# A change to a kernel

A Trainium2 kernel in raw Bass. Each change is traced through the code before it is run; then its result is given, and at the end why.

## The inputs

From the reference program:

~~~python
D_MODEL = 1024
BATCH = 1
SEQ = 256
DEPTH = 2
DEC_BATCH = 8
DEC_SEQ = 8
PAST_LEN = 2048
PAGE_SIZE = 128
N_A_LAYERS = DEPTH // 2
N_B_LAYERS = DEPTH - N_A_LAYERS
FFN_DIM = 2816
GDN_HEADS = 8
GDN_DK = 128
GDN_DV = 128
GDN_QK_DIM = GDN_HEADS * GDN_DK
GDN_V_DIM = GDN_HEADS * GDN_DV
GDN_CONV_DIM = 2 * GDN_QK_DIM + GDN_V_DIM
GDN_IN_DIM = GDN_CONV_DIM + GDN_V_DIM + 2 * GDN_HEADS
CONV_W = 4
GDN_CHUNK = 64
MLA_HEADS = 8
Q_LORA = 512
KV_LORA = 256
NOPE_DIM = 128
ROPE_DIM = 64
V_HEAD_DIM = 128
QK_HEAD_DIM = NOPE_DIM + ROPE_DIM
ROPE_THETA = 10000.0
Q_BLOCK = 128
EPS = 1e-6
kernel_name = "yoco_gdn_mla_macaron_decode_step"
~~~

The reference program's inputs, by name, type and shape:

~~~text
x_prompt: float32 [1, 256, 1024]
x_sample: float32 [8, 8, 1024]
state_gdn: float32 [1, 8, 8, 128, 128]
state_conv: float32 [1, 8, 3, 3072]
cache_ckv: float32 [160, 128, 256]
cache_kpe: float32 [160, 128, 64]
page_table: int32 [8, 16]
norm_pre: float32 [2, 3, 1024]
norm_post: float32 [2, 3, 1024]
ffn_in: float32 [2, 2, 1024, 5632]
ffn_out: float32 [2, 2, 2816, 1024]
gdn_w_in: float32 [1, 1024, 4112]
gdn_conv_w: float32 [1, 4, 3072]
gdn_dt_bias: float32 [1, 8]
gdn_a_log: float32 [1, 8]
gdn_norm: float32 [1, 128]
gdn_w_out: float32 [1, 1024, 1024]
mla_kvin_norm: float32 [1024]
mla_w_dkv: float32 [1024, 320]
mla_kv_norm: float32 [256]
mla_w_uk: float32 [256, 1024]
mla_w_uv: float32 [256, 1024]
mla_w_dq: float32 [1, 1024, 512]
mla_q_norm: float32 [1, 512]
mla_w_uq: float32 [1, 512, 1536]
mla_w_o: float32 [1, 1024, 1024]
~~~

## The kernel

This version passes the check below. Parts that the changes do not touch are left out, as marked.

~~~python
from contextlib import ExitStack
import numpy as np
import concourse.bass as bass
from concourse import mybir
from concourse.alu_op_type import AluOpType as ALU
ACT = mybir.ActivationFunctionType
AX = mybir.AxisListType
F32 = mybir.dt.float32
F32R = mybir.dt.float32r
I32 = mybir.dt.int32
P = 128
D_MODEL, SEQ, DEC_B, DEC_S = 1024, 256, 8, 8
FFN_DIM, HEADS, CONV_W = 2816, 8, 4
PAST, PAGE, KV_LORA, ROPE, NOPE, Q_LORA = 2048, 128, 256, 64, 128, 512
# ... lines 15 to 18 left out
CHUNK = 16 * P
# ... lines 20 to 22 left out
SEQ_PAGES = PAST // PAGE
# ... lines 24 to 27 left out
PARTS = [("ffn0", HT + HT // 2), ("gates", 1), ("qkv", 12), ("z", 4), ("gdn_out", 4), ("ffn1", HT + HT // 2),
         ("kv", 2), ("ffn2", HT + HT // 2), ("dq", 2), ("uq", 3), ("uk", 1), ("uv", 1), ("mla_out", 4),
         ("ffn3", HT + HT // 2)]
BASE, NCHUNK = {}, 0
for _name, _n in PARTS:
    BASE[_name] = NCHUNK
    NCHUNK += _n
CONSTS = [("ident", P), ("mask_p", P), ("mask_s", NSMP), ("level", NLEV * P), ("reset", TOK),
# ... lines 36 to 46 left out
def constants():
# ... lines 48 to 51 left out
    put("ident", np.eye(P, dtype=np.float32))
    put("mask_p", (j <= i).astype(np.float32))
    js, is_ = np.arange(NSMP)[:, None], np.arange(NSMP)[None, :]
    same = js // DEC_S == is_ // DEC_S
# ... lines 56 to 84 left out
def build(nc, io):
    ctx = ExitStack()
    with ctx:
        def sb(name, shape, dt=F32, where=ctx):
            return where.enter_context(nc.sbuf_tensor(name, shape, dt))
        def sem(name):
            return ctx.enter_context(nc.semaphore(name))
        raw = [sb(f"raw{i}", [P, CHUNK]) for i in range(2)]
# ... lines 93 to 112 left out
        ctok = sb("ctok", [P, 3, KV_LORA])
        pages = sb("pages", [1, NPAGES], I32)
        ident = con[:, 0:P]
# ... lines 116 to 131 left out
        AW = 27672
# ... lines 133 to 138 left out
        marena = sb("marena", [P, AW - H2 - 2 * 2 * HEADS * TOK], F32, s3)
# ... lines 140 to 142 left out
        bank = [psum[:, i, :] for i in range(8)]
# ... lines 144 to 147 left out
        raw_landed = [sem(f"raw_landed{i}") for i in range(2)]
        hi_ready, lo_ready, chunk_done = sem("hi_ready"), sem("lo_ready"), sem("chunk_done")
        con_landed, x_landed, ones_set = sem("con_landed"), sem("x_landed"), sem("ones_set")
        halfpost_set = sem("halfpost_set")
        y_done, y_copied, y_squared, y_summed = sem("y_done"), sem("y_copied"), sem("y_squared"), sem("y_summed")
        stat_done, ln_done, rpost_ready, rpre_ready = sem("stat_done"), sem("ln_done"), sem("rpost_ready"), sem("rpre_ready")
        y_scaled, y_copied_act = sem("y_scaled"), sem("y_copied_act")
        x_ready, x_squared, x_summed = sem("x_ready"), sem("x_squared"), sem("x_summed")
        h_hi_ready, h_lo_ready = sem("h_hi_ready"), sem("h_lo_ready")
        g_ready, u_ready, e_ready, d_ready = sem("g_ready"), sem("u_ready"), sem("e_ready"), sem("d_ready")
        rd_ready, gu_ready, hid_ready = sem("rd_ready"), sem("gu_ready"), sem("hid_ready")
        hid_hi_ready, hid_lo_ready = sem("hid_hi_ready"), sem("hid_lo_ready")
        out_done = sem("out_done")
        def load_chunk(sp, c0, pair=0):
            c = c0 + 2 * pair
            if c0 >= 2:
                sp.wait_ge(lo_ready, c - 1)
            sp.dma_start(raw[c0 % 2][:, :], io["wts"][bass.ds(c, 1), :, :].rearrange("a p n -> p (a n)")) \
              .then_inc(raw_landed[c0 % 2], 16)
        def split_hi(act, c0, pair=0):
# ... lines 168 to 172 left out
            act.activation(w_hi[c0 % 2][:, :], raw[c0 % 2][:, :], ACT.Copy).then_inc(hi_ready, 1)
        def split_lo(eng, c0, pair=0):
            if isinstance(pair, int) and c0 + 2 * pair >= NCHUNK:
                return
            eng.wait_ge(hi_ready, c0 + 2 * pair + 1)
            eng.wait_ge(lo_ready, c0 + 2 * pair)
            eng.tensor_tensor(w_lo[c0 % 2][:, :], raw[c0 % 2][:, :], w_hi[c0 % 2][:, :].bitcast(F32),
                              ALU.subtract).then_inc(lo_ready, 1)
        def wtile(w, c0, t, n=P):
            return w[c0 % 2][:, t * P:t * P + n]
        def dense_in(pe, c0, pair, N, K, outs, src_hi, src_lo):
            pe.wait_ge(hi_ready, c0 + 2 * pair + 1)
            for n in range(N):
# ... lines 186 to 188 left out
                if n == 0:
                    pe.wait_ge(lo_ready, c0 + 2 * pair + 1)
# ... lines 191 to 193 left out
        def dense_pair(pe, c0, outs0, outs1, first, stat_q):
            pe.wait_ge(hi_ready, c0 + 1)
            pe.wait_ge(lo_ready, c0 + 1)
# ... lines 197 to 219 left out
            pe.wait_ge(lo_ready, c0 + 2)
# ... lines 221 to 224 left out
        def dense_out(pe, c0, pair, srcs, start, stop, done_sem=None, taken=None):
            pe.wait_ge(hi_ready, c0 + 2 * pair + 1)
            pe.wait_ge(lo_ready, c0 + 2 * pair + 1)
            for m in range(KT):
# ... lines 229 to 231 left out
                for kk, (s_hi, s_lo) in enumerate(srcs):
                    pe.matmul(o, wtile(w_hi, c0, 2 * m + kk), s_hi, start=(start and kk == 0), stop=False)
                    pe.matmul(o, wtile(w_hi, c0, 2 * m + kk), s_lo, start=False, stop=False)
# ... lines 235 to 255 left out
        def post_dve_sum(dve, s, gcol, c1=None):
# ... lines 257 to 274 left out
            if c1 is not None:
                dve.wait_ge(raw_landed[c1 % 2], 16 * (c1 // 2 + 1))
                dve.wait_ge(chunk_done, c1 - 1)
                dve.tensor_copy(w_hi[c1 % 2][:, :], raw[c1 % 2][:, :]).then_inc(hi_ready, 1)
# ... lines 279 to 369 left out
        def ffn_pe(pe, f, stat_q=None, late=None):
# ... lines 371 to 391 left out
            def down(c0, k, pair=0, **kw):
                srcs = [(hid_hi[:, bass.ds(k + q, 1), :].rearrange("p a t -> p (a t)"),
                         hid_lo[:, bass.ds(k + q, 1), :].rearrange("p a t -> p (a t)")) for q in range(2)]
# ... lines 395 to 405 left out
        def ffn_act(act, f):
            c = BASE[f"ffn{f}"]
            def tile(i, c0, t, pair=0, j=0):
# ... lines 409 to 416 left out
                act.activation(hid_hi[:, bass.ds(t, 1), :].rearrange("p a t -> p (a t)"), f_h[i][:, :], ACT.Copy) \
# ... lines 418 to 428 left out
        def ffn_dve(dve, f):
            c = BASE[f"ffn{f}"]
            def tile(i, c0, t, pair=0):
# ... lines 432 to 439 left out
                one = lambda a: a[:, bass.ds(t, 1), :].rearrange("p a t -> p (a t)")
# ... lines 441 to 521 left out
        s0_landed, gate_copied = sem("s0_landed"), sem("gate_copied")
        gate_act, gate_dve, cols_t, cols_ready = sem("gate_act"), sem("gate_dve"), sem("cols_t"), sem("cols_ready")
        pre_ready, conv_first, conv_step, conv_exp = sem("pre_ready"), sem("conv_first"), sem("conv_step"), sem("conv_exp")
        silu_step, sig_ready, qkv_ready, pad_ready = sem("silu_step"), sem("sig_ready"), sem("qkv_ready"), sem("pad_ready")
        QK0 = 8
        zr_ready, z_ready = sem("zr_ready"), sem("z_ready")
        packed, pack_out = sem("packed"), sem("pack_out")
        qk_sq, qk_summed, qk_r, factor_wide, qk_normed = sem("qk_sq"), sem("qk_summed"), sem("qk_r"), sem("factor_wide"), sem("qk_normed")
        gr_done, eg_ready, dt_diff, dt_exp, dt_ready = sem("gr_done"), sem("eg_ready"), sem("dt_diff"), sem("dt_exp"), sem("dt_ready")
        kb_ready, lkqk_done, ltqt_ready = sem("kb_ready"), sem("lkqk_done"), sem("ltqt_ready")
        tk_done, tk_ready, qg_ready = sem("tk_done"), sem("tk_ready"), sem("qg_ready")
        lm_ready, x_done, x_taken, pq_ready = sem("lm_ready"), sem("x_done"), sem("x_taken"), sem("pq_ready")
        d_done, q_done, q_taken = sem("d_done"), sem("q_done"), sem("q_taken")
        e_pe, e_act, e_dve = sem("e_pe"), sem("e_act"), sem("e_dve")
        vx_ready, su_done, s0_decayed, s0_ready = sem("vx_ready"), sem("su_done"), sem("s0_decayed"), sem("s0_ready")
        st_out, sp_out = sem("st_out"), sem("sp_out")
        o_sq, o_r, o_step = sem("o_sq"), sem("o_r"), sem("o_step")
        ss_out, oh_ready, ol_ready = sem("ss_out"), sem("oh_ready"), sem("ol_ready")
        def gdn_in_pe(pe):
# ... lines 541 to 554 left out
            for k, r in enumerate([b_row, row(6), row(7), g_row]):
                for u, (t0, n) in enumerate(UT):
                    last = pe.matmul(bank[5][0:n, (k * 3 + u) * 8:(k * 3 + u) * 8 + 8], r[:, t0:t0 + n],
                                     ident[0:HEADS, 0:HEADS], start=True, stop=True)
# ... lines 559 to 566 left out
        def gdn_in_act(act):
# ... lines 568 to 587 left out
            def chunk(i, t, c0, pair):
                for n in range(2):
                    act.wait_ge(pre_ready, 2 * (t + n + 1))
                    act.wait_ge(qkv_ready, 2 * (t + n) + 2)
                    one = pre[:, bass.ds(t + n, 1), 0:CONVN].rearrange("p a n -> p (a n)")
                    w0 = par[:, bass.ds(POFF["conv"] + CONV_W * (t + n), 1)]
# ... lines 594 to 611 left out
        def gdn_in_dve(dve):
# ... lines 613 to 647 left out
            def front(i, t, c0, pair=0):
                dve.wait_ge(chunk_done, c0 + 2 * pair + 1)
                for n in range(2):
                    b = bank[2 * (c0 % 2) + n]
                    one = pre[:, bass.ds(t + n, 1), :].rearrange("p a n -> p (a n)")
# ... lines 653 to 657 left out
                for w in range(1, CONV_W):
                    for n in range(2):
# ... lines 660 to 663 left out
                        one = pre[:, bass.ds(t + n, 1), w:w + CONVN].rearrange("p a n -> p (a n)")
                        dve.scalar_tensor_tensor(out=cb[2 * i + n], in0=one,
                                                 scalar=par[:, bass.ds(POFF["conv"] + CONV_W * (t + n) + w, 1)],
                                                 in1=cb[2 * i + n], op0=ALU.mult, op1=ALU.add).then_inc(conv_step, 1)
            def silu(i, t):
                for n in range(2):
                    c, e = C_OFF[2 * i + n], E_OFF[2 * i + n]
                    dve.wait_ge(sig_ready, t + n + 1)
                    one = qkvz[:, bass.ds(t + n, 1), :].rearrange("p a n -> p (a n)")
# ... lines 673 to 703 left out
        def gdn_in_pool(pool):
# ... lines 705 to 714 left out
            pool.dma_start(io["conv_t"], arena[:, A_PACK:A_PACK + 24 * 27]).then_inc(pack_out, 16)
            pool.wait_ge(qkv_ready, QK0 + 48)
            pool.dma_start(at(A_PRE, G * DEC_B * P), io["s0"][0]).then_inc(s0_landed, 16)
# ... lines 718 to 721 left out
        def qk_pe(pe, z):
# ... lines 723 to 731 left out
            else:
                pe.wait_ge(qk_r, 1)
                for t in range(8 * (z - 2), 8 * (z - 2) + 8):
                    if t >= 3:
                        pe.wait_ge(qk_normed, t - 2)
                    elif t == 0:
                        pe.wait_ge(cols_ready, 2)
                    pe.matmul(bank[5 + t % 3][:, 0:TOK], ident[0:NQK, t:t + 1].to_broadcast([NQK, P]), q_row,
# ... lines 740 to 761 left out
        def core_pe(pe, g):
# ... lines 763 to 776 left out
            for i in range(G):
                pick = ident[0:HEADS, G * g + i:G * g + i + 1].to_broadcast([HEADS, P])
# ... lines 779 to 791 left out
            for u, (t0, n) in enumerate(UT):
                if u > 0:
                    pe.wait_ge(ltqt_ready, 6 * g + 2 * u)
                for i in range(G):
                    pe.transpose(bank[TKB[u][0]][0:n, i * P:(i + 1) * P], k(i, u), ident)
                for i in range(G):
                    last = pe.transpose(bank[TKB[u][1]][0:n, i * P:(i + 1) * P], v(i, u), ident)
# ... lines 799 to 807 left out
            def transpose_p(lv, u):
                n = UT[u][1]
                pe.wait_ge(pq_ready, pq_at(g, lv, u))
                for i in range(G):
                    last = pe.transpose(ebank(u)[:, i * n:(i + 1) * n], U(PM, i, u), ident[0:n, 0:n])
                last.then_inc(q_done, 1)
            for lv in range(NLEV + 1):
                for u in range(3):
                    n = UT[u][1]
                    if (lv, u) in SI:
# ... lines 818 to 820 left out
                        for i in range(G):
                            rhs = ident[0:n, 0:n] if lv == 0 else U(PM, i, u)
# ... lines 823 to 874 left out
            for i in range(G):
                last = pe.transpose(bank[7][0:NSMP, i * P:(i + 1) * P], VNT[:, i, :], ident)
# ... lines 877 to 890 left out
            for i in range(G):
# ... lines 892 to 897 left out
                if i == 2:
                    pe.wait_ge(o_r, g + 1)
                    pe.wait_ge(e_dve, NE_DVE * g + 6)
                    for n in range(G):
                        pe.matmul(bank[OWB[n]][:, 0:TOK], ident[0:G, n:n + 1].to_broadcast([G, P]), o_row,
# ... lines 903 to 910 left out
        def core_act(act, g):
# ... lines 912 to 919 left out
            for lv in range(1, NLEV + 1):
                for u in range(3):
                    t0, n = UT[u]
                    if (lv, u) in XI:
                        act.wait_ge(x_done, NST * g + SI[(lv, u)] + 1)
                        src = bank[3 * u][:, 0:512] if u < 2 else bank[6][0:NSMP, 0:G * NSMP]
                        act.activation(XM[0:n, :, t0:t0 + n], src.rearrange("p (h n) -> p h n", h=G), ACT.Copy) \
                           .then_inc(x_taken, 1)
                    if (lv - 1, u) in XI:
                        act.wait_ge(q_done, len(XS) * g + XI[(lv - 1, u)] + 1)
                        src = bank[3 * u + 2][:, 0:512] if u < 2 else bank[7][0:NSMP, G * NSMP:2 * G * NSMP]
                        act.activation(QM[0:n, :, t0:t0 + n], src.rearrange("p (h n) -> p h n", h=G), ACT.Copy) \
# ... lines 932 to 934 left out
            act.activation(NW1, e(0, P), ACT.Copy).then_inc(e_act, 1)
            act.wait_ge(e_pe, NE_PE * g + 3)
            act.activation(NQ(g)[:, :, 0, :], e(2, NSMP), ACT.Copy).then_inc(e_act, 1)
            act.wait_ge(e_pe, NE_PE * g + 4)
            act.activation(S1, e(3, P), ACT.Copy).then_inc(e_act, 1)
            act.wait_ge(e_pe, NE_PE * g + 6)
            act.activation(VNT, bank[6][:, :].rearrange("p (h w n) -> p h w n", h=G, w=2)[:, :, 0, :], ACT.Copy) \
# ... lines 942 to 980 left out
        def core_dve2(dve, g):
            for lv, u in STEPS:
# ... lines 983 to 987 left out
                if lv == 0:
                    idb = ident[0:n, 0:n].unsqueeze(1).to_broadcast([n, G, n])
# ... lines 990 to 1061 left out
        def core_pool(pool, g):
# ... lines 1063 to 1083 left out
            pool.dma_start(io["sgp"][g], at(G * P, G * P)).then_inc(sp_out, 16)
            pool.wait_ge(s0_ready, 2 * G * (g + 1))
            pool.dma_start(io["sgs"][g], at(A_PRE, G * DEC_B * P)).then_inc(ss_out, 16)
            if g + 1 < NG:
                pool.wait_ge(ss_out, 16 * (g + 1))
                pool.dma_start(at(A_PRE, G * DEC_B * P), io["s0"][g + 1]).then_inc(s0_landed, 16)
# ... lines 1090 to 1092 left out
        def gout_act(act):
# ... lines 1094 to 1096 left out
            for h in range(HEADS):
                act.activation(h_hi[:, h, :], y[:, h, :], ACT.Copy).then_inc(oh_ready, 1)
# ... lines 1099 to 1109 left out
        kv_taken, kv_sq, kv_sum, latent_r, kv_step, kv_rot, kv_ready = (sem(n) for n in (
            "kv_taken", "kv_sq", "kv_sum", "latent_r", "kv_step", "kv_rot", "kv_ready"))
        kv_out = sem("kv_out")
# ... lines 1113 to 1125 left out
        def kv_act(act):
# ... lines 1127 to 1136 left out
            rsqrt_act(act, bank[4][:, 0:TOK], STATS["ckv"], r_post[:, :], 1 / KV_LORA, latent_r)
# ... lines 1138 to 1154 left out
            for ct in range(2):
                dve.scalar_tensor_tensor(out=ckvT[:, ct, :], in0=ckvT[:, ct, :], scalar=pp("kvn", ct), in1=r_post[:, :],
                                         op0=ALU.mult, op1=ALU.mult).then_inc(kv_ready, 1)
            dve.wait_ge(kv_rot, 1)
            dve.tensor_tensor(kp_s, bank[5][0:ROPE, 0:TOK], cc("sin", TOK, ROPE), ALU.mult).then_inc(kv_step, 1)
            dve.wait_ge(kv_step, 2)
            dve.tensor_tensor(kpeT[:, :], kp_c, kp_s, ALU.add).then_inc(kv_ready, 1)
        def kv_pool(pool):
            pool.wait_ge(kv_ready, 3)
            pool.dma_start(io["ckv_t"], ckvT[:, :, :]).then_inc(kv_out, 16)
            pool.dma_start(io["kpe_t"], kpeT[:, :]).then_inc(kv_out, 16)
        NP = DEC_B // 2
        QP = 4
        NQT = SEQ_PAGES // QP
        NUN = NP * NQT
        HP = PAGE // 2
        PGW = 2 * P + HP
        UW = QP * 2 * PGW
        CW_ = QP * 2 * 2 * P
        NTS = 3
        qlat = marena[:, 0:16 * TOK].rearrange("p (c h t) -> p c h t", c=2, h=HEADS)
        o_ = 16 * TOK
        uoff = [h_plain[:, 0:UW], h_plain[:, UW:2 * UW], marena[:, o_:o_ + UW]]
# ... lines 1178 to 1184 stand in the diff
        RQ, RT = (BASE["uk"] + 1) % 2, BASE["uk"] % 2
        qpk = raw[RT][:, 0:3 * NP * P].rearrange("p (c b q) -> p c b q", c=3, b=NP)
        pts = raw[RQ][:, 0:QP * P].rearrange("p (g q) -> p g q", g=QP)
        ptn = raw[RQ][0:NSMP, 512:512 + NP * P].rearrange("p (b q) -> p b q", b=NP)
        osb = raw[RQ][:, 1024:1024 + KV_LORA]
        ps_ = [yflat[:, i * 256:(i + 1) * 256] for i in range(4)]
        pt_ = [yflat[:, 1024 + i * 256:1024 + (i + 1) * 256].rearrange("p (k q) -> p k q", k=2) for i in range(2)]
        pbuf = [yflat[:, 1536 + i * 512:1536 + (i + 1) * 512] for i in range(2)]
        pst = ssx
        sn = r_post[:, 0:NP * NSMP]
        oacc = [sqx[p][:, 0:KV_LORA] for p in range(NP)]
        ust = lambda i, j: lnv[:, 8 * i + j:8 * i + j + 1]
# ... lines 1197 to 1202 stand in the diff
             "qpe_ready", "uk_done", "qlat_ready", "ctok_ready"))
        (ps_done, ps_masked, ps_max, ps_exp, ps_norm, pt_done, pt_taken, po_done, po_hi, po_lo) = (sem(n) for n in (
            "ps_done", "ps_masked", "ps_max", "ps_exp", "ps_norm", "pt_done", "pt_taken", "po_done", "po_hi", "po_lo"))
        (q_packed, n_scores, n_stat, n_exp, n_tr, n_trt, n_pv, n_acc) = (sem(n) for n in (
            "q_packed", "new_scores", "new_stat", "new_exp", "new_transposed", "new_t_taken", "new_values",
            "new_acc"))
        (s_done, s_mx, s_exp, s_alpha, s_tr, s_trt, c_tr, c_dve, c_act, pv_page, s_l, s_o, s_nrm, s_ot, s_hi, s_lo) = (
            sem(n) for n in ("scores_done", "unit_max", "numerators", "unit_alpha", "num_transposed", "num_t_taken",
                             "page_transposed", "plain_dve", "plain_act", "values_page", "denominator", "values_merged",
                             "out_normed", "out_transposed", "out_hi", "out_lo"))
        qlat0_ready = sem("qlat0_ready")
        PU = [(h, qt) for h in range(HEADS) for qt in range(2)]
        def mla_q_pe(pe):
            c = BASE["dq"]
            dense_pair(pe, c, [bank[0][:, 0:TOK], bank[1][:, 0:TOK]], [bank[2][:, 0:TOK], bank[3][:, 0:TOK]], 5 * KT, 4)
            for u, (t0, n) in enumerate(UT):
                b = bank[6] if u < 2 else bank[7]
                for ct in range(2):
                    o = (u % 2) * 256 + ct * P
                    last = pe.transpose(b[0:n, o:o + P], ckvT[:, ct, t0:t0 + n], ident)
            last.then_inc(kv_rot, 1)
            pe.wait_ge(dq_taken, 1)
            keep_busy(pe, 4, 0)
# ... lines 1226 to 1237 left out
            c = BASE["uk"]
            pe.wait_ge(hi_ready, c + 1)
            pe.wait_ge(lo_ready, c + 1)
# ... lines 1241 to 1260 left out
        def mla_q_act(act):
# ... lines 1262 to 1271 left out
            for t in range(4):
                act.wait_ge(dq_n, t + 1)
                act.activation(ol_hi[:, 8 + t, :], qd[:, t, :], ACT.Copy).then_inc(qn_hi, 1)
            c = BASE["uq"]
            for half_ in range(2):
                act.wait_ge(chunk_done, c + 1 + half_)
                for n in range(4):
                    act.activation(ol_hi[:, 4 * half_ + n, :], bank[4 * half_ + n][:, 0:TOK], ACT.Copy).then_inc(qn_hi, 1)
                split_hi(act, c + 2 + half_)
            act.wait_ge(chunk_done, c + 3)
            for n in range(4):
                act.activation(y[:, n, :], bank[n][:, 0:TOK], ACT.Copy).then_inc(qp_taken, 1)
            split_hi(act, c + 4)
            for h in range(HEADS):
                act.wait_ge(uk_done, 2 * h + 1)
                act.activation(qlat[:, 0, h, :], bank[(2 * h + 4) % 8][:, 0:TOK], ACT.Copy).then_inc(qlat0_ready, 1)
        def mla_q_dve(dve):
# ... lines 1289 to 1305 left out
            dve.tensor_copy(ctok[0:NSMP, 2, :], bank[7][0:NSMP, 0:KV_LORA]).then_inc(ctok_ready, 1)
# ... lines 1307 to 1329 left out
            for h in range(HEADS):
                if h < HEADS - 1:
                    dve.wait_ge(uk_done, 2 * h + 2)
                else:
                    dve.wait_ge(chunk_done, BASE["uk"] + 1)
# ... lines 1335 to 1337 left out
                rows = slice(ROPE * q, ROPE * q + ROPE)
                dve.wait_ge(qp_step, 4 + n + 1)
                dve.tensor_tensor(qpe[:, h, :], y[rows, 4 + n, :], y[rows, n, :], ALU.add).then_inc(qpe_ready, 1)
        S_BANK, PS_BANK, PP_BANK, PO_BANK, T_BANK, V_BANK, C_BANK = 0, 2, 3, 3, 4, 5, (6, 7)
# ... lines 1342 to 1351 left out
        def p_numerators_pe(pe, m):
# ... lines 1353 to 1356 left out
            for kt in range(qt + 1):
                last = pe.transpose(bank[PP_BANK][:, kt * P:(kt + 1) * P], ps_[m % 4][:, kt * P:(kt + 1) * P], ident)
# ... lines 1359 to 1374 left out
        def p_transposed_act(act, m):
# ... lines 1376 to 1379 left out
            act.activation(pt_[m % 2][:, 0:qt + 1, :],
                           bank[PP_BANK][:, 0:(qt + 1) * P].rearrange("p (k q) -> p k q", k=qt + 1), ACT.Copy) \
               .then_inc(pt_taken, 1)
        def p_high_act(act, m):
            h, qt = PU[m]
            act.wait_ge(po_done, m + 1)
            act.activation(ol_hi[:, 2 * h:2 * h + 2, qt * P:(qt + 1) * P],
                           bank[PO_BANK][:, 0:2 * P].rearrange("p (c q) -> p c q", c=2), ACT.Copy).then_inc(po_hi, 1)
# ... lines 1388 to 1415 left out
        def new_scores_pe(pe):
            pe.wait_ge(q_packed, 4)
            ks = slice(SEQ, TOK)
            for p in range(NP):
                o = bank[V_BANK][:, p * NSMP:(p + 1) * NSMP]
# ... lines 1421 to 1424 left out
        def new_bank(p):
            return bank[PO_BANK if p < 2 else V_BANK][:, (p % 2) * KV_LORA:(p % 2 + 1) * KV_LORA]
        def new_values_pe(pe):
            pe.wait_ge(n_exp, NP)
            for p in range(NP):
                last = pe.transpose(bank[T_BANK][0:NSMP, p * P:(p + 1) * P], sn[:, p * NSMP:(p + 1) * NSMP], ident)
# ... lines 1431 to 1442 left out
        def new_transposed_act(act):
            act.wait_ge(n_tr, 1)
            act.wait_ge(lo_ready, BASE["uk"] + 2)
            act.activation(ptn, bank[T_BANK][0:NSMP, 0:NP * P].rearrange("p (b q) -> p b q", b=NP), ACT.Copy) \
               .then_inc(n_trt, 1)
        def new_mask_dve(dve):
            dve.wait_ge(n_scores, 1)
            dve.tensor_tensor(sn, bank[V_BANK][:, 0:NP * NSMP], cc("smask", NP * NSMP), ALU.add).then_inc(n_stat, 1)
# ... lines 1451 to 1458 left out
        def scores_pe(pe, i):
            p = i // NQT
            t = slot[i % NTS]
            pe.wait_ge(aland[i % NTS], 16 * QP * (i // NTS + 1))
            pe.wait_ge(bland[i % NTS], 16 * QP * (i // NTS + 1))
            if i >= 1:
                pe.wait_ge(s_exp, i)
            else:
                pe.wait_ge(q_packed, 4)
            o = [[bank[S_BANK + f][s * NSMP:(s + 1) * NSMP, 0:QP * HP].rearrange("p (g n) -> p g n", g=QP) for f in range(2)]
                 for s in range(2)]
            for w in range(2):
                for f in range(2):
                    for s in range(2):
                        pe.matmul(o[s][f], qpk[:, w, p, s * NSMP:(s + 1) * NSMP],
                                  t[:, :, s, w * P + f * HP:w * P + (f + 1) * HP], start=(w == 0), stop=False)
            for s, f in ((0, 0), (1, 1), (0, 1), (1, 0)):
                rows = slice(f * ROPE, (f + 1) * ROPE)
                last = pe.matmul(o[s][f], qpk[rows, 2, p, s * NSMP:(s + 1) * NSMP], t[rows, :, s, 2 * P:PGW],
                                 start=False, stop=True)
            last.then_inc(s_done, 1)
        def s_banks():
            return psum[:, S_BANK:S_BANK + 2, 0:QP * HP].rearrange("p f (g n) -> p f g n", g=QP)
        def numerators_pe(pe, i):
            pe.wait_ge(s_exp, i + 1)
            pe.wait_ge(s_trt, i) if i else pe.wait_ge(n_trt, 1)
# ... lines 1485 to 1520 stand in the diff
        def attention_pe(pe):
            pe.wait_ge(qlat_ready, 2 * 5)
            keep_busy(pe, 2, 4)
            pe.wait_ge(qlat_ready, 2 * HEADS)
            pe.wait_ge(qpe_ready, HEADS)
            p_scores_pe(pe, 0)
            for n in range(NUN):
                scores_pe(pe, n)
                if n == 0:
                    new_scores_pe(pe)
# ... lines 1531 to 1543 stand in the diff
                    p_values_pe(pe, n)
                    p_scores_pe(pe, n + 1)
                if n > 0 and n % NQT == 0:
                    outputs_pe(pe, n // NQT - 1)
            numerators_pe(pe, NUN - 1)
            p_numerators_pe(pe, NU - 1)
            values_pe(pe, NUN - 1)
            p_values_pe(pe, NU - 1)
            outputs_pe(pe, NP - 1)
        def attention_act(act):
            def numerators(i):
                act.wait_ge(s_mx, 3 * (i + 1))
                if i >= 2:
                    act.wait_ge(s_tr, i - 1)
                act.activation(pbuf[i % 2].rearrange("p (g f n) -> p f g n", g=QP, f=2), s_banks(), ACT.Exp, scale=SCALE,
                               bias=ust(i, 2), accum_out=ust(i, 3)) \
                   .then_inc(s_exp, 1)
                old = ust(i - 1, 1) if i % NQT else nst(0, i // NQT)
                act.activation(ust(i, 4), old, ACT.Exp, scale=SCALE, bias=ust(i, 2)).then_inc(s_alpha, 1)
            def transposed(i):
# ... lines 1564 to 1574 stand in the diff
                for c in range(2):
                    act.activation(olv(ol_hi, p, c), obank(c), ACT.Copy).then_inc(s_hi, 1)
            pack_act(act)
            for n in range(NUN):
                if n < NU - 1:
                    p_exp_act(act, n)
                if n == 0:
                    new_exp_act(act)
                else:
                    transposed(n - 1)
# ... lines 1585 to 1592 stand in the diff
                    p_high_act(act, n)
                else:
                    p_exp_act(act, n)
                if n > 0 and n % NQT == 0:
                    high(n // NQT - 1)
            transposed(NUN - 1)
            p_transposed_act(act, NU - 1)
            p_high_act(act, NU - 1)
            high(NP - 1)
            split_hi(act, BASE["uk"] + 2)
        def olv(a, p, c):
            t0 = SEQ + 2 * DEC_S * p
            return a[:, c:2 * HEADS:2, t0:t0 + 2 * DEC_S].rearrange("p h (s t) -> p s h t", s=2)
        def obank(c):
            return bank[C_BANK[0]][:, c * P:(c + 1) * P].rearrange("p (s h t) -> p s h t", s=2, h=HEADS)
        def attention_dve(dve):
            def row_max(i):
                dve.wait_ge(s_done, i + 1)
                dve.tensor_reduce(ust(i, 0), psum[:, S_BANK:S_BANK + 2, 0:QP * HP], AX.XY, ALU.max).then_inc(s_mx, 1)
                dve.wait_ge(s_mx, 3 * i + 1)
                old = ust(i - 1, 1) if i % NQT else nst(0, i // NQT)
# ... lines 1614 to 1625 stand in the diff
                if i % NQT:
                    dve.wait_ge(s_l, i)
                old = ust(i - 1, 5) if i % NQT else nst(2, p)
                dve.scalar_tensor_tensor(out=ust(i, 5), in0=old, scalar=ust(i, 4), in1=ust(i, 3), op0=ALU.mult, op1=ALU.add) \
                   .then_inc(s_l, 1)
                dve.wait_ge(pv_page, QP * (i + 1))
                dve.wait_ge(s_o, i) if i % NQT else dve.wait_ge(n_acc, NP)
                dve.scalar_tensor_tensor(out=oacc[p], in0=oacc[p], scalar=ust(i, 4), in1=bank[V_BANK][:, 0:KV_LORA],
                                         op0=ALU.mult, op1=ALU.add).then_inc(s_o, 1)
            def norm(p):
                i = NQT * p + NQT - 1
                dve.wait_ge(s_l, i + 1)
                dve.reciprocal(ust(i, 6), ust(i, 5)).then_inc(s_nrm, 1)
                dve.wait_ge(s_nrm, 2 * p + 1)
                dve.wait_ge(s_o, i + 1)
                if p:
                    dve.wait_ge(s_ot, p)
                dve.tensor_scalar(osb, oacc[p], ust(i, 6), None, ALU.mult).then_inc(s_nrm, 1)
            def low(p):
                for c in range(2):
                    dve.wait_ge(s_hi, 2 * p + 2)
                    dve.tensor_tensor(olv(ol_lo, p, c), obank(c), olv(ol_hi, p, c).bitcast(F32), ALU.subtract).then_inc(s_lo, 1)
            pack_dve(dve)
            split_lo(dve, BASE["uk"] + 1)
            for n in range(NUN):
                p_mask_dve(dve, n)
                if n < NU - 1:
                    p_norm_dve(dve, n)
# ... lines 1654 to 1665 stand in the diff
                    p_low_dve(dve, n)
                else:
                    p_norm_dve(dve, n)
                if n > 0 and n % NQT == 0:
                    low(n // NQT - 1)
            merge(NUN - 1)
            norm(NP - 1)
            p_low_dve(dve, NU - 1)
            low(NP - 1)
            split_lo(dve, BASE["uk"] + 2)
        def qpk_dst(c):
            return qpk[:, c, :, :].rearrange("p b (s h t) -> p (b s) h t", s=2, h=HEADS)
        def qlat_smp(c):
            return qlat[:, c, :, SEQ:TOK].rearrange("p h (b t) -> p b h t", b=DEC_B)
        def qpe_smp():
            return qpe[:, :, SEQ:TOK].rearrange("p h (b t) -> p b h t", b=DEC_B)
        def pack_pool(pool):
            pool.wait_ge(lo_ready, BASE["uk"] + 1)
            pool.wait_ge(chunk_done, BASE["uk"] + 1)
            pool.wait_ge(qlat0_ready, HEADS)
            pool.tensor_copy(qpk_dst(0), qlat_smp(0)).then_inc(q_packed, 1)
        def pack_dve(dve):
            dve.wait_ge(qlat_ready, 2 * HEADS)
            dve.tensor_copy(qpk_dst(1), qlat_smp(1)).then_inc(q_packed, 1)
            dve.wait_ge(qpe_ready, HEADS)
            dve.tensor_copy(qpk_dst(2)[0:ROPE], qpe_smp()).then_inc(q_packed, 1)
        def pack_act(act):
            act.wait_ge(lo_ready, BASE["uk"] + 1)
            act.wait_ge(qpe_ready, HEADS)
            act.activation(qpk_dst(2)[ROPE:P], qpe_smp(), ACT.Copy).then_inc(q_packed, 1)
        def page_of(eng, b, n):
            return eng.value_load(pages[0:1, SEQ_PAGES * b + n:SEQ_PAGES * b + n + 1], min_val=0, max_val=io["n_phys"] - 1)
# ... lines 1698 to 1708 stand in the diff
            pe.wait_ge(lo_ready, c + 1)
            pe.wait_ge(s_lo, 2 * NP)
            pe.wait_ge(po_lo, NU)
            for h in range(HEADS):
                o = bank[h][:, 0:TOK]
                for ct in range(2):
                    t = 2 * h + ct
                    pe.matmul(o, wtile(w_hi, c, t), ol_hi[:, t, :], start=(ct == 0), stop=False)
                    pe.matmul(o, wtile(w_hi, c, t), ol_lo[:, t, :], start=False, stop=False)
                    last = pe.matmul(o, wtile(w_lo, c, t), ol_hi[:, t, :], start=False, stop=(ct == 1))
                last.then_inc(uk_done if h < HEADS - 1 else chunk_done, 1)
        def uv_act(act):
            for h in range(HEADS):
                if h < HEADS - 1:
                    act.wait_ge(uk_done, 2 * HEADS - 1 + h + 1)
                else:
                    act.wait_ge(chunk_done, BASE["uv"] + 1)
                act.activation(h_hi[:, h, :], bank[h][:, 0:TOK], ACT.Copy).then_inc(oh_ready, 1)
            split_hi(act, BASE["uv"] + 2)
        def uv_dve(dve):
            for h in range(HEADS):
                dve.wait_ge(oh_ready, HEADS + h + 1)
                dve.tensor_tensor(h_lo[:, h, :], bank[h][:, 0:TOK], h_hi[:, h, :].bitcast(F32), ALU.subtract).then_inc(ol_ready, 1)
# ... lines 1732 to 1743 left out
            post_act(act, s, c_last, gcol)
            rsqrt_act(act, bank[0][:, 0:TOK], STATS[f"post{s}"], r_post[:, :], 1 / D_MODEL, rpost_ready)
        def rpre_act(act, p):
            st = STATS[f"pre{p}"]
            rsqrt_act(act, bank[4][:, 0:TOK], st, r_pre[:, :], 1 / D_MODEL, rpre_ready)
        block = ctx.enter_context(nc.Block())
        @block.sync
        def _(sp):
            sp.dma_start(x[:, :, :], io["x_t"]).then_inc(x_landed, 16)
            sp.dma_start(par[:, :], io["params"]).then_inc(x_landed, 16)
            load_chunk(sp, 0)
            load_chunk(sp, 1)
            sp.dma_start(con[:, :], io["consts"]).then_inc(con_landed, 16)
            sp.dma_start(pages[:, :], io["page_table"]).then_inc(con_landed, 16)
            with sp.Fori(0, (BASE["uk"] - 1) // 2) as j:
                for i in range(2):
                    load_chunk(sp, 2 + i, j)
            sp.wait_ge(con_landed, 32)
            sp.wait_ge(chunk_done, BASE["dq"] + 2)
            load_pages(sp, 0, aland, 0)
            load_pages(sp, 0, aland, 1)
            load_chunk(sp, BASE["uk"] + 1)
            sp.wait_ge(qn_hi, 4)
# ... lines 1767 to 1772 stand in the diff
            sp.wait_ge(pv_page, QP * NUN)
            sp.wait_ge(s_ot, NP)
            load_chunk(sp, BASE["uk"] + 3)
            load_chunk(sp, BASE["uk"] + 4)
            c = BASE["uk"] + 5
            with sp.Fori(0, (NCHUNK - c) // 2) as j:
                for i in range(2):
                    load_chunk(sp, c + i, j)
            for m in range(0, KT, 2):
                sp.wait_ge(x_ready, 5 * KT + m + 2)
                sp.dma_start(io["y_t"][:, m:m + 2, :], x[:, m:m + 2, :]).then_inc(out_done, 16)
            sp.wait_ge(out_done, 16 * (KT // 2))
        @block.gpsimd
        def _(pool):
            pool.memset(ones[:, :], 1.0).then_inc(ones_set, 1)
            pool.memset(epsc[:, :], EPS).then_inc(ones_set, 1)
            pool.memset(onec[:, :], 1.0).then_inc(ones_set, 1)
            ffn_pool(pool, 0)
            pool.wait_ge(chunk_done, BASE["gates"])
            pool.dma_start(arena[:, A_HIST:A_HIST + 24 * DEC_B * 3], io["hist"]).then_inc(s0_landed, 16)
            gdn_in_pool(pool)
            for g in range(NG):
                core_pool(pool, g)
            ffn_pool(pool, 1)
            kv_pool(pool)
            ffn_pool(pool, 2)
            pool.wait_ge(con_landed, 32)
            pool.wait_ge(chunk_done, BASE["dq"] + 2)
            load_pages(pool, 1, bland, 0)
            load_pages(pool, 1, bland, 1)
# ... lines 1803 to 1811 stand in the diff
            pool.wait_ge(pack_out, 16)
            pool.wait_ge(kv_out, 32)
        @block.scalar
        def _(act):
            nc.scalar.preload_act_table_set("natural_log_exp_and_others")
            act.wait_ge(x_landed, 32)
            first_pre_act(act)
            act.wait_ge(ones_set, 3)
            rpre_act(act, 0)
            ffn_act(act, 0)
            stage_act(act, 0, BASE["gates"] - 1, half(0))
            pre_act(act, 1, 1, gpre(1), q=1)
            rpre_act(act, 1)
            gdn_in_act(act)
            for g in range(NG):
                core_act(act, g)
            gout_act(act)
            out_act_splits(act, "gdn_out")
            stage_act(act, 1, BASE["ffn1"] - 1, full(1))
            pre_act(act, 2, 2, gpre(2), q=2)
            rpre_act(act, 2)
            ffn_act(act, 1)
            stage_act(act, 2, BASE["kv"] - 1, half(2))
# ... lines 1835 to 1926 left out
def pack_weights(i):
# ... lines 1928 to 1941 left out
    kv[:, 0:KV_LORA + ROPE] = i["mla_w_dkv"]
# ... lines 1943 to 1947 left out
    uk = i["mla_w_uk"].reshape(2, P, HEADS, NOPE)
    out["uk"] = uk.transpose(3, 2, 0, 1).reshape(1, P, 16, P)
# ... lines 1950 to 1963 left out
    put("onorm", col(i["gdn_norm"][0]))
    put("conv", i["gdn_conv_w"][0].reshape(CONV_W, 24, P).transpose(2, 1, 0).reshape(P, -1))
    put("dt", i["gdn_dt_bias"][0][:, None])
    put("alog", i["gdn_a_log"][0][:, None])
    return out
def kernel(**inputs):
    import concourse.bacc as bacc
    from concourse.bass_utils import run_bass_kernel_spmd
    i = {k: np.asarray(v) for k, v in inputs.items()}
    feature_major = lambda a: np.ascontiguousarray(a.T.reshape(-1, P, a.shape[0]).transpose(1, 0, 2))
    xs = np.concatenate([i["x_prompt"].reshape(SEQ, D_MODEL), i["x_sample"].reshape(NSMP, D_MODEL)])
    arrays = {
        "x_t": feature_major(xs),
        "wts": pack_weights(i),
        "params": pack_params(i),
        "consts": constants(),
        "hist": i["state_conv"][0].transpose(2, 0, 1).reshape(24, P, DEC_B, 3).transpose(1, 0, 2, 3).reshape(P, -1),
        "s0": i["state_gdn"][0].reshape(DEC_B, 2, 4, P, P).transpose(1, 3, 2, 0, 4).reshape(2, P, -1),
    }
    n_phys = i["cache_ckv"].shape[0]
    cache_t = np.zeros((n_phys, P, 2 * P + PAGE // 2), np.float32)
    cache_t[:, :, 0:2 * P] = i["cache_ckv"].reshape(n_phys, PAGE, 2, P).transpose(0, 3, 2, 1).reshape(n_phys, P, 2 * P)
    for f in range(2):
# ... lines 1987 to 1992 stand in the diff
    io = {n: nc.dram_tensor(n, a.shape, mybir.dt.from_np(a.dtype), kind="ExternalInput").ap() for n, a in arrays.items()}
    io["n_phys"] = n_phys
    outs = {"ckv_t": (P, 2, TOK), "kpe_t": (ROPE, TOK), "y_t": (P, KT, TOK), "conv_t": (P, 24 * 27), "sgp": (2, P, 4 * P), "sgs": (2, P, 4 * DEC_B * P)}
    for n, shape in outs.items():
        io[n] = nc.dram_tensor(n, shape, F32, kind="ExternalOutput").ap()
    build(nc, io)
    r = run_bass_kernel_spmd(nc, [arrays], core_ids=[0]).results[0]
    y_t = r["y_t"].transpose(2, 1, 0).reshape(TOK, D_MODEL)
    conv = r["conv_t"].reshape(P, 24, 9, 3).transpose(2, 3, 1, 0).reshape(9, 3, 24 * P)
    sgp = r["sgp"].reshape(2, P, 4, P).transpose(0, 2, 1, 3).reshape(1, 1, HEADS, P, P)
    sgs = r["sgs"].reshape(2, P, 4, DEC_B, P).transpose(3, 0, 2, 1, 4).reshape(1, DEC_B, HEADS, P, P)
    ckv = r["ckv_t"].transpose(2, 1, 0).reshape(TOK, KV_LORA)
    kpe = r["kpe_t"].T
    new = lambda a: (a[:SEQ].reshape(1, SEQ, -1), a[SEQ:].reshape(DEC_B, DEC_S, -1))
    (yp, ys), (cp, cs), (kp, ks) = new(y_t), new(ckv), new(kpe)
    return yp, ys, sgp, conv[None, 0:1], cp, kp, sgs, conv[None, 1:], cs, ks
~~~

## The check

Each version is built for the chip and then run in the instruction-level simulator with its race detector on. The run must end, and the outputs must be finite and agree with the reference within bounds. A version can fail by a data race, a semaphore race, a deadlock, NaN or inf, wrong values, a read of memory that it has not written, or a refusal by the build. The simulator fills memory that was never written with NaN and refuses most reads of bytes that still belong to an earlier tile. The race detector takes semaphore waits and drains, with what follows from them, as order. Queue order serves between TensorE's matmuls and transposes, except in the row-tile case below; on another engine it does not order a compute instruction's write after an earlier compute instruction's read, whatever the distance. It also counts as data races, when nothing orders them, two engines on one PSUM bank and 32-partition quadrant, reads included; two matmuls from different row tiles of one tiling mode into one bank and quadrant; and two Pool instructions in which different Q7 cores both read or both write the same 16 partitions, the cores being counted from each operand's start partition. A wait on an engine's compute instruction covers its earlier compute instructions. Most reads of SBUF or PSUM bytes last written under another tensor's name are refused, padding included.

## Change 1, to the kernel above

~~~diff
--- before.py
+++ after.py
@@ -1178,7 +1178,10 @@
         slot = [u.rearrange("p (g s n) -> p g s n", g=QP, s=2) for u in uoff]
         qd = marena[:, o_:o_ + 4 * TOK].rearrange("p (t n) -> p t n", t=4)
         o_ += UW
-        plain = marena[:, o_:o_ + CW_].rearrange("p (g s c) -> p g s c", g=QP, s=2)
+        plain_a = marena[:, o_:o_ + CW_ // 2].rearrange("p (g c) -> p g c", g=QP)
+        plain_b = [[marena[:, o_ + CW_ // 2 + g * KV_LORA:o_ + CW_ // 2 + (g + 1) * KV_LORA] for g in range(QP)],
+                   [raw[BASE["uk"] % 2][:, 1536 + g * KV_LORA:1536 + (g + 1) * KV_LORA] for g in range(2)]
+                   + [raw[(BASE["uk"] + 1) % 2][:, 1280 + g * KV_LORA:1280 + (g + 1) * KV_LORA] for g in range(2)]]
         o_ += CW_
         qpe = marena[0:ROPE, o_:o_ + HEADS * TOK].rearrange("p (h t) -> p h t", h=HEADS)
         assert 2 * UW <= H2 and o_ + HEADS * TOK <= AW - H2 - 2 * 2 * HEADS * TOK
@@ -1197,6 +1200,8 @@
         nst = lambda j, p=0, n=1: lnv[:, 128 + 4 * j + p:128 + 4 * j + p + n]
         aland = [sem(f"aland{i}") for i in range(NTS)]
         bland = [sem(f"bland{i}") for i in range(NTS)]
+        spland = [sem(f"spland{i}") for i in range(2)]
+        ppland = [sem(f"ppland{i}") for i in range(2)]
         (dq_taken, dq_sq, dq_sum, dq_n, qn_hi, qn_lo, qp_taken, qp_rot, qp_step, qpe_ready, uk_done,
          qlat_ready, ctok_ready) = (sem(n) for n in (
              "dq_taken", "dq_sq", "dq_sum", "dq_n", "qn_hi", "qn_lo", "qp_taken", "qp_rot", "qp_step",
@@ -1485,36 +1490,32 @@
             for g in range(QP):
                 last = pe.transpose(bank[T_BANK][:, g * P:(g + 1) * P], pbuf[i % 2][:, g * P:(g + 1) * P], ident)
             last.then_inc(s_tr, 1)
-        def page_plain_pe(pe, i, g):
-            if g == 0:
-                pe.wait_ge(c_dve, 2 * i) if i else None
-                if i and i % NQT == 1 and i > NQT:
-                    pe.wait_ge(s_lo, 2 * (i // NQT))
-            elif g == 1:
-                pe.wait_ge(c_act, 2 * i) if i else None
-            elif g == 2:
-                pe.wait_ge(c_dve, 2 * i + 1)
-            else:
-                pe.wait_ge(c_act, 2 * i + 1)
-            for s in range(2):
+        def page_plain_pe(pe, i, j):
+            if i:
+                pe.wait_ge(c_act if j else c_dve, i)
+            if j == 0 and i % NQT == 1 and i > NQT:
+                pe.wait_ge(s_lo, 2 * (i // NQT))
+            for g in range(2):
                 for w in range(2):
-                    o = (2 * s + w) * P
-                    last = pe.transpose(bank[C_BANK[g % 2]][:, o:o + P], slot[i % NTS][:, g, s, w * P:(w + 1) * P], ident)
+                    o = (2 * g + w) * P
+                    last = pe.transpose(bank[C_BANK[j]][:, o:o + P], slot[i % NTS][:, 2 * j + g, 0, w * P:(w + 1) * P], ident)
             last.then_inc(c_tr, 1)
         def values_pe(pe, i):
             pe.wait_ge(s_trt, i + 1)
-            pe.wait_ge(c_dve, 2 * (i + 1))
-            pe.wait_ge(c_act, 2 * (i + 1))
+            pe.wait_ge(c_dve, i + 1)
+            pe.wait_ge(c_act, i + 1)
+            pe.wait_ge(spland[i % 2], 16 * 2 * (i // 2 + 1))
+            pe.wait_ge(ppland[i % 2], 16 * 2 * (i // 2 + 1))
             pe.wait_ge(s_o, i) if i else pe.wait_ge(n_acc, NP)
             for g in range(QP):
                 for s in range(2):
                     rows = slice(s * NSMP, (s + 1) * NSMP)
-                    last = pe.matmul(bank[V_BANK][rows, 0:KV_LORA], pts[:, g, rows], plain[:, g, s, :],
+                    last = pe.matmul(bank[V_BANK][rows, 0:KV_LORA], pts[:, g, rows], plain_b[i % 2][g] if s else plain_a[:, g, :],
                                      start=(g == 0), stop=(g == QP - 1))
                 last.then_inc(pv_page, 1)
         def outputs_pe(pe, p):
             pe.wait_ge(s_nrm, 2 * (p + 1))
-            pe.wait_ge(c_dve, min(2 * NUN, 2 * (NQT * (p + 1) + 1)))
+            pe.wait_ge(c_dve, min(NUN, NQT * (p + 1) + 1))
             for ct in range(2):
                 last = pe.transpose(bank[C_BANK[0]][:, ct * P:(ct + 1) * P], osb[:, ct * P:(ct + 1) * P], ident)
             last.then_inc(s_ot, 1)
@@ -1531,13 +1532,11 @@
                 else:
                     numerators_pe(pe, n - 1)
                 page_plain_pe(pe, n, 0)
-                page_plain_pe(pe, n, 1)
                 if n < NU - 1:
                     p_numerators_pe(pe, n)
                 if n > 0:
                     values_pe(pe, n - 1)
-                page_plain_pe(pe, n, 2)
-                page_plain_pe(pe, n, 3)
+                page_plain_pe(pe, n, 1)
                 if n == 0:
                     new_values_pe(pe)
                 if n < NU - 1:
@@ -1564,11 +1563,11 @@
                 act.wait_ge(s_tr, i + 1)
                 act.wait_ge(pv_page, QP * i) if i else act.wait_ge(lo_ready, BASE["uk"] + 2)
                 act.activation(pts, bank[T_BANK][:, :].rearrange("p (g q) -> p g q", g=QP), ACT.Copy).then_inc(s_trt, 1)
-            def copy_plain(i, g):
-                act.wait_ge(c_tr, QP * i + g + 1)
+            def copy_plain(i):
+                act.wait_ge(c_tr, 2 * i + 2)
                 if i:
-                    act.wait_ge(pv_page, QP * (i - 1) + g + 1)
-                act.activation(plain[:, g, :, :], bank[C_BANK[g % 2]][:, :].rearrange("p (s c) -> p s c", s=2), ACT.Copy) \
+                    act.wait_ge(pv_page, QP * i)
+                act.activation(plain_a[:, 2:4, :], bank[C_BANK[1]][:, :].rearrange("p (g c) -> p g c", g=2), ACT.Copy) \
                    .then_inc(c_act, 1)
             def high(p):
                 act.wait_ge(s_ot, p + 1)
@@ -1585,8 +1584,7 @@
                 numerators(n)
                 if n < NU - 1:
                     p_transposed_act(act, n)
-                copy_plain(n, 1)
-                copy_plain(n, 3)
+                copy_plain(n)
                 if n == 0:
                     new_transposed_act(act)
                 if n < NU - 1:
@@ -1614,12 +1612,11 @@
                 dve.tensor_tensor(ust(i, 1), ust(i, 0), old, ALU.max).then_inc(s_mx, 1)
                 dve.wait_ge(s_mx, 3 * i + 2)
                 dve.tensor_scalar(ust(i, 2), ust(i, 1), -SCALE, None, ALU.mult).then_inc(s_mx, 1)
-            def copy_plain(i, g):
-                dve.wait_ge(c_tr, QP * i + g + 1)
+            def copy_plain(i):
+                dve.wait_ge(c_tr, 2 * i + 1)
                 if i:
-                    dve.wait_ge(pv_page, QP * (i - 1) + g + 1)
-                dve.tensor_copy(plain[:, g, :, :], bank[C_BANK[g % 2]][:, :].rearrange("p (s c) -> p s c", s=2)) \
-                   .then_inc(c_dve, 1)
+                    dve.wait_ge(pv_page, QP * (i - 1) + 2)
+                dve.tensor_copy(plain_a[:, 0:2, :], bank[C_BANK[0]][:, :].rearrange("p (g c) -> p g c", g=2)).then_inc(c_dve, 1)
             def merge(i):
                 p = i // NQT
                 dve.wait_ge(s_alpha, i + 1)
@@ -1654,12 +1651,11 @@
                 if n == 0:
                     new_mask_dve(dve)
                 row_max(n)
-                copy_plain(n, 0)
+                copy_plain(n)
                 if n > 0:
                     merge(n - 1)
                     if n % NQT == 0:
                         norm(n // NQT - 1)
-                copy_plain(n, 2)
                 if n == 0:
                     new_acc_dve(dve)
                 if n < NU - 1:
@@ -1698,11 +1694,21 @@
         def load_pages(eng, s, land, i):
             p, q = i // NQT, i % NQT
             if i >= NTS:
-                eng.wait_ge(c_tr, QP * (i - NTS + 1))
+                eng.wait_ge(c_tr, 2 * (i - NTS + 1))
             for g in range(QP):
                 n = page_of(eng, 2 * p + s, QP * q + g)
                 eng.dma_start(slot[i % NTS][:, g, s, :], io["cache_t"][bass.ds(n, 1), :, :].rearrange("a p n -> p (a n)")) \
                    .then_inc(land[i % NTS], 16)
+        def load_plain(eng, f, land, i):
+            p, q = i // NQT, i % NQT
+            if i >= 2:
+                eng.wait_ge(pv_page, QP * (i - 1))
+            elif i == 1:
+                eng.wait_ge(lo_ready, BASE["uk"] + 1 + f)
+            for g in (2 * f, 2 * f + 1):
+                n = page_of(eng, 2 * p + 1, QP * q + g)
+                eng.dma_start(plain_b[i % 2][g], io["cache_c"][bass.ds(n, 1), :, :].rearrange("a p c -> p (a c)")) \
+                   .then_inc(land[i % 2], 16)
         def uv_pe(pe):
             c = BASE["uv"]
             pe.wait_ge(hi_ready, c + 1)
@@ -1767,6 +1773,9 @@
             sp.wait_ge(qn_lo, 4)
             for i in range(2, NUN):
                 load_pages(sp, 0, aland, i)
+                load_plain(sp, 0, spland, i - 2)
+            for i in range(NUN - 2, NUN):
+                load_plain(sp, 0, spland, i)
             sp.wait_ge(n_scores, 1)
             sp.wait_ge(s_done, NUN)
             load_chunk(sp, BASE["uk"] + 2)
@@ -1803,9 +1812,13 @@
             pool.wait_ge(qn_hi, 4)
             pool.wait_ge(qn_lo, 4)
             load_pages(pool, 1, bland, 2)
+            load_plain(pool, 1, ppland, 0)
             pack_pool(pool)
             for i in range(NTS, NUN):
                 load_pages(pool, 1, bland, i)
+                load_plain(pool, 1, ppland, i - 2)
+            for i in range(NUN - 2, NUN):
+                load_plain(pool, 1, ppland, i)
             ffn_pool(pool, 3)
             pool.wait_ge(ss_out, 16 * NG)
             pool.wait_ge(sp_out, 16 * NG)
@@ -1987,6 +2000,7 @@
         cache_t[:, f * ROPE:(f + 1) * ROPE, 2 * P:] = \
             i["cache_kpe"][:, f * (PAGE // 2):(f + 1) * (PAGE // 2), :].transpose(0, 2, 1)
     arrays["cache_t"] = cache_t
+    arrays["cache_c"] = i["cache_ckv"]
     arrays["page_table"] = i["page_table"].reshape(1, NPAGES)
     arrays = {n: np.ascontiguousarray(a) for n, a in arrays.items()}
     nc = bacc.Bacc("TRN2", target_bir_lowering=False, num_devices=1)
~~~

### Trace

1. The hunks in order.
- Hunk 1: `plain` (CW_ = 2048 columns of `marena`) becomes `plain_a` (first 1024 columns, 4 pages by 256) and `plain_b`, two buffers of four 256-column pieces. Buffer 0 is the second 1024 columns; buffer 1 is two pieces of `raw[uk%2]` from 1536 and two of `raw[(uk+1)%2]` from 1280.
- Hunk 2: new semaphores `spland[0..1]`, `ppland[0..1]`.
- Hunk 3: `page_plain_pe` transposes only s = 0, two pages per bank (banks 6 and 7), two `c_tr` per unit. `values_pe` and `outputs_pe` have new counts.
- Hunk 4: PE order, two calls in place of four.
- Hunks 5 to 8: ACT and DVE each make one `copy_plain` per unit.
- Hunk 9: `load_pages` count; new `load_plain`.
- Hunks 10, 11: SP and Pool call `load_plain`.
- Hunk 12: `cache_c`, the untransposed cache.

2. Sizes. HT is left out, but "ffn0" having `HT + HT // 2` chunks with FFN_DIM 2816 = 22·128 gives 33. Then gates is at 33, qkv 34, z 46, gdn_out 50, ffn1 54, kv 87, ffn2 89, dq 122, uq 124, uk 127, uv 128. So uk%2 = 1, RT = 1, RQ = 0. NP = 4, NQT = 4, NUN = 16, CHUNK = 2048.

3. Do the pieces overlap residents of `raw`? `qpk` is `raw[1]` 0:1536 and the pieces are 1536:2048. In `raw[0]`, `pts` is 0:512, `ptn` 512:1024, `osb` 1024:1280 and the pieces 1280:1792. All are disjoint and inside 2048.

4. First occupation of `raw` by buffer 1. `load_plain` with i = 1 runs `eng.wait_ge(lo_ready, BASE["uk"] + 1 + f)`. SP (f = 0) waits for 128, which means chunk 127 in `raw[1]` has had its low split, and `split_lo` itself waits for the high split. Pool (f = 1) waits for 129, the low split of chunk 128 in `raw[0]`. Both old readers are finished. Later odd units wait `pv_page` ≥ 4(i−1), so i = 3 waits for 8, the end of `values_pe(1)`. The start is ordered.

5. Buffer 0 for i = 0 has no wait in `load_plain`, but SP has passed `qn_lo` 4 and issued `load_pages(2)`, and Pool likewise. It lies after slot 2, and `qd` (1280 columns) lies within slot 2's 2560 columns, so there is no overlap with `qd`. What earlier scopes kept at that address is left out.

6. Landing counts. Each of SP and Pool sends two DMAs per unit, 32 per unit and parity. `values_pe` waits `16 * 2 * (i // 2 + 1)`: 32 for i = 0 and 1, 64 for i = 2, 256 for i = 15. The next pair on a semaphore is issued only after `values_pe(i)` has consumed the first pair, so the increments of two units cannot mix, and only full counts are waited for.

7. Transposes and copies. Unit 0: `c_tr` 1 then 2; DVE waits 2i+1 = 1, ACT 2. For unit 7: PE waits `c_dve` 7 and `c_act` 7; DVE waits `c_tr` 15 and `pv_page` 4·6+2 = 26, which is pages 0 and 1 of `values_pe(6)`; ACT waits 16 and 28. `plain_a[:, 0:2]` is last read by exactly those two pages. `values_pe(6)` waits `c_dve` 7 and `c_act` 7, both from copies of unit 6. Closed for WAR and RAW.

8. Bank 6 against `outputs_pe`. For p = 0, at n = 4, `c_dve` ≥ 5 means copy 4 has drained bank 6. The next transposes into it are unit 5's, and `i % NQT == 1 and i > NQT` makes them wait `s_lo` 2. For p = 3 the minimum gives 16, the last copy. The counts match.

9. Can it deadlock? SP at i = 4: `load_pages(4)` waits `c_tr` 4 (unit 1), then `load_plain(2)` waits `pv_page` 4, from `values_pe(0)` at n = 1. That needs `spland[0]` 32, already issued at i = 2. `values_pe(n-1)` sits between the two `page_plain_pe` calls of n; DVE's copy n precedes `merge(n-1)`, and values n−1 needs only `merge(n-2)`. Last trips: `load_plain(14)` waits 52, `load_plain(15)` waits 56. No cycle appears.

10. Data: `cache_c[n]` is token by feature, 128 by 256, the same rows that the transposes used to rebuild; page index and g agree with `load_pages` for s = 1. The DMA is F32 to F32 into SBUF, from SP and Pool, with no cast.

11. Release of `raw`. After the loops SP runs `sp.wait_ge(s_done, NUN)` and `load_chunk(sp, BASE["uk"] + 2)`. That chunk is 129, so it writes all 2048 columns of `raw[1]`, with only `lo_ready` ≥ 128 inside. Is `raw[1]` free at `s_done` 16? It was when it held `qpk`, since `scores_pe(15)` is its last reader. Now columns 1536:2048 also hold pages 0 and 1 of unit 15.

12. Who reads them last? `values_pe(pe, NUN - 1)` runs after the loop, well behind `scores_pe(15)`, which raises `s_done` to 16. Between them stand numerators 14, values 14 and numerators 15. The wait that would cover it, `sp.wait_ge(pv_page, QP * NUN)`, comes after the load of chunk 129, guarding only chunks 130 on. SP's own last wait on `pv_page` is 56, the end of unit 13.

13. Could the load be held otherwise? SP's `load_plain(15)` targets the same columns just before it, with no wait on `spland[1]`. The Trainium skill (DMA engines) states that two DMAs through the same queue are not ordered, and that only the completion semaphore orders them. So write against write in `raw[1]` 1536:2048 is also unordered. `lo_ready` 128 was met long before. Nothing closes it.

14. `raw[0]` by contrast: chunk 130 waits `pv_page` 64 and `s_ot` 4, after every reader of its pieces. That half is sound.

15. Ranking. The unordered pair is present on every schedule: chunk 129's DMA against unit 15's page DMA and against the PE reads of `values_pe(15)`. Wrong values in the last pair would follow from it, but the race detector meets the pair first. No earlier failure was found on the printed lines. The forecast is a data race on `raw[1]` near the end of the attention.

Verdict before the run: it fails with a data race (chance of passing: 4 in 100).

### Result

The version failed with a data race.

~~~text
RaceCondition: Single-core race (core 0)
WRITE(raw1) without proper synchronization with prior op WRITE(raw1) that updates spland1 to 240, but this WRITE only waited on spland1 >= 224. Both are SDMA packets (numbered per (queue, engine) ring, over the whole run, in the order their producers registered them): prior is packets on HWDGE queue of SP (qSPDynamicHW) engines 0,1,2,3,4,5,6,7,8,9,10,11,12,13,14,15 (#227 on engine 0); current is packets on HWDGE queue of SP (qSPDynamicHW) engines 0,1,2,3,4,5,6,7,8,9,10,11,12,13,14,15 (#229 on engine 0): same ring (engine 0), but no packet from #227 up to (not including) #229 carries DMB or WB, [cut]
Prior Instruction I-1448 :  SP DMACopy out=[dt.float32@raw1_set+1536:[[2048, 128], [1, 256]], R64[SP_bcreg0_lo:SP_bcreg0_hi]] in=[dt.float32@cache_c_set:R[SP_tmp_1446][[256, 128], [1, 256]], R64[SP_bcreg0_lo:SP_bcreg0_hi]] queue=qSPDynamicHW mode=Copy oob_is_err=True cce_op=AluOpType.bypass single_packet=False ant_dge_precooked=True  update:S[spland1]+=16
Current Instruction I-1466 :  SP DMACopy wait:S[lo_ready]>=128 out=[dt.float32@raw1_set:[[2048, 128], [1, 2048]]] in=[dt.float32@wts_set+33816576:[[2048, 128], [1, 2048]]] queue=qSPDynamicHW mode=Copy oob_is_err=True cce_op=AluOpType.bypass single_packet=False ant_dge_precooked=True  update:S[raw_landed1]+=16
~~~

## Trying a fix

Steps 11 to 13 found it. I-1448 is page 0 of unit 15, raising `spland1` to 240; I-1466 is chunk 129, ordered only past unit 13's 224. The repair needs `pv_page` 64 before that load, covering landings and PE reads. The message is cut after "DMB or WB".

~~~diff
--- before.py
+++ after.py
@@ -1779,6 +1779,6 @@
             sp.wait_ge(n_scores, 1)
             sp.wait_ge(s_done, NUN)
+            sp.wait_ge(pv_page, QP * NUN)
             load_chunk(sp, BASE["uk"] + 2)
-            sp.wait_ge(pv_page, QP * NUN)
             sp.wait_ge(s_ot, NP)
             load_chunk(sp, BASE["uk"] + 3)
~~~

`values_pe(15)` waits for `spland[1]` at 256 and raises `pv_page` to 64, so chunk 129 then follows both page writes and their PE reads. No deadlock is expected: that unit needs nothing of chunk 129, whose splits stand at the ends of the ACT and DVE attention code. All counts stay. The remaining risk is a later fault that this race hid, or wrong values, since outputs were never compared. Chance of passing: 91 in 100.

The patched version passed the check.

The run confirms that waiting for `pv_page` 64 before chunk 129 closes the reported race, that no later fault was hidden, and that the outputs agree; the patched version was not run on a chip. It cures the fault and keeps the whole change. It gives up the overlap of chunk 129's load with the last unit's values. Since `raw[1]` holds only pages 0 and 1 of unit 15, a wait for 62 there would also order the load, untested.

## Why change 1 failed

The rule is on the DMA page of the Trainium skill and in the message: a DMA's write is not ordered after an earlier DMA's write, even on one ring, unless something orders it, here a wait that covers the earlier DMA's completion. In the earlier passing kernel `raw[1]` held `qpk` here, with `scores_pe(15)` its last reader, so `s_done` sufficed. A chip would be exposed to harm, because the chunk can overwrite pages still to be read (not run).

The trace in hindsight. The forecast was right. Steps 11 to 13 decided it, and step 13 named the reported write pair. One word is false, in step 9: "values n−1 needs only `merge(n-2)`". `values_pe(n-1)` also waits for `s_trt` n, `c_dve` n, `c_act` n and both landing semaphores, and for n = 1 it waits for `n_acc` in place of a merge; the absence of a cycle still holds, and the patched version ran to its end. Step 2 rested on the left-out `HT`; the source offset 33816576 = 129 · 262144 confirms uk = 127. Step 5 left earlier users of the `marena` columns open; the patched version leaves those loads alone and the check found no race there. The reads by `values_pe(15)` in step 15, a second unordered access, are not in the message; the moved wait closes them too.

To carry over. When a change puts new data into spare columns of a buffer that a later DMA refills whole, recheck that refill's waits against the new data's last landing and last reader, not only the old tenant's.
